# A change to a kernel

A Trainium2 kernel in Tile. Each change is traced through the code before it is run; then its result is given, and at the end why.

## The inputs

From the reference program:

~~~python
D_MODEL = 1024
BATCH = 1
SEQ = 128
DEPTH = 1
DEC_BATCH = 1
DEC_SEQ = 512
PAST_LEN = 128
GRID_W = 64
N_HEADS = 16
N_KV_HEADS = 4
HEAD_DIM = 64
ATT_WIDTH = N_HEADS * HEAD_DIM
KV_WIDTH = N_KV_HEADS * HEAD_DIM
CONV_WIDTH = D_MODEL
CONV_K = 3
D_FF = 2816
Q_BLOCK = 128
ROPE_THETA = 10000.0
AXIS_DIM = HEAD_DIM // 2
N_ADA = 6
EPS = 1e-6
IN_SPLITS = (ATT_WIDTH, KV_WIDTH, KV_WIDTH, CONV_WIDTH, CONV_WIDTH, CONV_WIDTH, D_MODEL, D_MODEL)
IN_WIDTH = 3 * CONV_WIDTH + ATT_WIDTH + 2 * KV_WIDTH + 2 * D_MODEL
kernel_name = "hybrid_diffusion_prefix_gqa_shortconv_step"
_drawn_inputs = setup_inputs
def setup_inputs(seed: int = 0) -> dict:
    key = jax.random.key(seed)
    ks = jax.random.split(key, 24)
    f32 = jnp.float32
    nrm = lambda k, shape, s: (jax.random.normal(k, shape, f32) * s)
    gain = lambda k, shape: 1.0 + 0.05 * jax.random.normal(k, shape, f32)
    return {
        "x_prompt": nrm(ks[0], (BATCH, SEQ, D_MODEL), 1.0),
        "x_sample": nrm(ks[1], (DEC_BATCH, DEC_SEQ, D_MODEL), 1.0),
        "cache_k": nrm(ks[2], (DEC_BATCH, DEPTH, PAST_LEN, N_KV_HEADS, HEAD_DIM), 1.0),
        "cache_v": nrm(ks[3], (DEC_BATCH, DEPTH, PAST_LEN, N_KV_HEADS, HEAD_DIM), 1.0),
        "c": nrm(ks[4], (DEC_BATCH, D_MODEL), 1.0),
        "c_ctx": nrm(ks[5], (D_MODEL,), 1.0),
        "w_ada": nrm(ks[6], (DEPTH, D_MODEL, N_ADA * D_MODEL), 0.5 * D_MODEL ** -0.5),
        "b_ada": nrm(ks[7], (DEPTH, N_ADA * D_MODEL), 0.01),
        "g_pre1": gain(ks[8], (DEPTH, D_MODEL)),
        "g_post1": gain(ks[9], (DEPTH, D_MODEL)),
        "g_pre2": gain(ks[10], (DEPTH, D_MODEL)),
        "g_post2": gain(ks[11], (DEPTH, D_MODEL)),
        "w_in": nrm(ks[12], (DEPTH, D_MODEL, IN_WIDTH), D_MODEL ** -0.5),
        "q_norm": gain(ks[13], (DEPTH, HEAD_DIM)),
        "k_norm": gain(ks[14], (DEPTH, HEAD_DIM)),
        "w_att_out": nrm(ks[15], (DEPTH, ATT_WIDTH, D_MODEL), ATT_WIDTH ** -0.5),
        "conv_w": nrm(ks[16], (DEPTH, CONV_K, CONV_WIDTH), CONV_K ** -0.5),
        "w_conv_out": nrm(ks[17], (DEPTH, CONV_WIDTH, D_MODEL), CONV_WIDTH ** -0.5),
        "w_o": nrm(ks[18], (DEPTH, D_MODEL, D_MODEL), D_MODEL ** -0.5),
        "w_up": nrm(ks[19], (DEPTH, D_MODEL, 2 * D_FF), D_MODEL ** -0.5),
        "conv_ffn": nrm(ks[20], (DEPTH, CONV_K, 2 * D_FF), CONV_K ** -0.5),
        "w_down": nrm(ks[21], (DEPTH, D_FF, D_MODEL), D_FF ** -0.5),
    }
def setup_inputs(seed=0):
    import zlib
    import numpy as np
    out = dict(_drawn_inputs(seed))
    spreads = {}
    factors = {'cache_k': 8.0,
     'cache_v': 8.0,
     'b_ada': 3.529,
     'g_post1': 3.463,
     'g_pre2': 2.903,
     'g_post2': 3.943,
     'q_norm': 8.0}
    for name, (base, spread) in spreads.items():
        noise = np.random.default_rng([zlib.crc32(name.encode()), seed]).standard_normal(out[name].shape)
        drawn = base * np.exp(spread * noise) if base else spread * noise
        out[name] = __import__('jax').numpy.asarray(drawn.astype(out[name].dtype))
    for name, factor in factors.items():
        out[name] = (out[name] * factor).astype(out[name].dtype)
    return out
~~~

## The kernel

This version passes the check below. Parts that the changes do not touch are left out, as marked.

~~~python
import math
from contextlib import ExitStack
import numpy as np
import concourse.bass as bass
import concourse.tile as tile
from concourse import mybir
from concourse.masks import make_identity
from concourse._compat import with_exitstack
F32 = mybir.dt.float32
F32R = mybir.dt.float32r
AF = mybir.ActivationFunctionType
ALU = mybir.AluOpType
AX = mybir.AxisListType
D = 1024
KT = 8
NCTX = 128
NTOK = 640
NT = 5
HD = 64
NH = 16
NKV = 4
DFF = 2816
NJ = DFF // 128
NCOL = 644
HALF = NCOL // 2
NACT = NCOL - 2
NRING = 4
FLAG = 3
DLAG = 4
EPS = 1e-6
# ... lines 31 to 38 stand in the diff
KADD = 1
F_LOAD = 5
F_TAB = 6
XB = 4
# ... lines 43 to 49 stand in the diff
    t = np.arange(n)
    row = (t // gw).astype(np.float32)
    col = (t % gw).astype(np.float32)
    inv = np.power(np.float32(10000.0), -np.arange(0, axis, 2, dtype=np.float32) / np.float32(axis)).astype(np.float32)
    out = np.zeros((n, 2, 2, 2, axis // 2), np.float32)
    for a, pos in enumerate((row, col)):
        ang = (pos[:, None] * inv[None, :]).astype(np.float32)
        c, s = np.cos(ang), np.sin(ang)
        out[:, 0, a, 0] = c
        out[:, 0, a, 1] = c
        out[:, 1, a, 0] = -s
        out[:, 1, a, 1] = s
    return np.ascontiguousarray(out.reshape(4, 128, 2, HD).transpose(1, 0, 2, 3))
@with_exitstack
def trunk_layer(ctx, tc, x_prompt, x_sample, cache_k, cache_v, c, c_ctx, w_ada, b_ada, g_pre1, g_post1, g_pre2,
# ... lines 65 to 67 left out
    V, S, G, PE = nc.vector, nc.scalar, nc.gpsimd, nc.tensor
# ... lines 69 to 77 left out
    const = ctx.enter_context(tc.tile_pool(name="const", bufs=1))
    wp = ctx.enter_context(tc.tile_pool(name="wp", bufs=3))
    ra = ctx.enter_context(tc.tile_pool(name="ra", bufs=1))
# ... lines 81 to 84 left out
    psa = single.enter_context(tc.tile_pool(name="psa", bufs=2, side="right", space=bass.MemoryType.PSUM))
    cnt = [0]
    def nm(s):
        cnt[0] += 1
        return f"{s}_{cnt[0]}"
    def region(pool, tag, shape, dtype, name):
        return pool.tile([128] + shape, dtype, tag=tag, name=name)
    def ps2():
        return ps.tile([128, 1024], F32, tag="s2", name=nm("s2"), bufs=3)
    def ps1():
        return psa.tile([128, 512], F32, tag="s1", name=nm("s1"), bufs=2)
    units = [(w_in, f, 1, O_K, 512) for f in range(KT)]
# ... lines 97 to 103 stand in the diff
        def __init__(self, parts, n):
            self.parts, self.n = parts, n
        def at(self, k, c0=0, cols=None):
            a = k * self.n + c0
            return tuple(x[:, a:a + (self.n if cols is None else cols)] for x in self.parts)
    def split(raw):
        n = raw.shape[1]
        hi = wp.tile([128, 1024], F32R, tag="whi", name=nm("whi"), bufs=3)
        lo = wp.tile([128, 1024], F32R, tag="wlo", name=nm("wlo"), bufs=3)
        S.activation(hi[:, :n], raw, AF.Copy)
# ... lines 114 to 127 stand in the diff
    def next_unit():
        i = state["next"]
        state["next"] += 1
        fetch(i + 3)
        cut_upto(i + 2)
        return state["cut"][i]
    def mm3(out, ah, al, bh, bl, start, stop):
        PE.matmul(out, ah, bh, start=start, stop=False)
        PE.matmul(out, ah, bl, start=False, stop=False)
        PE.matmul(out, al, bh, start=False, stop=stop)
    def gemm_block(out, unit, xh, xl, blk):
        b0, b1 = BLKS[blk]
        for k in range(KT):
            wh, wl = unit.at(k)
            mm3(out[:, OFF + b0:OFF + b1], wh, wl, xh[:, k, b0:b1], xl[:, k, b0:b1], k == 0, k == KT - 1)
    def gemm(xh, xl):
        unit, out = next_unit(), ps2()
        for blk in range(2):
            gemm_block(out, unit, xh, xl, blk)
        return out[:, OFF:OFF + NTOK]
    ident = const.tile([128, 128], F32, name="ident")
    make_identity(nc, ident)
    sel = const.tile([128, 32], F32, name="sel")
# ... lines 151 to 158 stand in the diff
    mod = const.tile([128, 4, 2, KT], F32, name="mod")
    bct = dp.tile([64, 128], F32, name="bct")
    hd = dp.tile([NT, 128, D], F32, name="hd")
    actd = dp.tile([NJ, 128, NACT], F32, name="actd")
    UH = region(ra, "r0", [KT, NTOK], F32R, "UH")
    UL = region(ra, "r1", [KT, NTOK], F32R, "UL")
    def rstd_of(ssq, n, inv, pool):
        var = pool.tile([128, n], F32, tag=f"var{n}", name=nm("var"), bufs=NT)
        r = pool.tile([128, n], F32, tag=f"rstd{n}", name=nm("rstd"), bufs=NT)
        G.tensor_scalar(out=var, in0=ssq, scalar1=inv, scalar2=EPS, op0=ALU.mult, op1=ALU.add)
        G.tensor_tensor(out=r, in0=var, in1=mhalf[:, :n], op=ALU.pow)
# ... lines 170 to 204 stand in the diff
        mrow = pool.tile([64, 128], F32, tag="mrow", name=nm("mrow"), bufs=1)
        V.tensor_copy(mrow[0:m, :], pt[0:m, 0:128])
        nc.sync.dma_start(bct[i0 * 2 * KT:i0 * 2 * KT + m, :], mrow[0:m, :])
    atts = ExitStack()
    kvp_ = atts.enter_context(tc.tile_pool(name="kv", bufs=1))
    with tc.tile_pool(name="pro", bufs=2) as pro:
        warm = pro.tile([128, 1], F32, name="warm", bufs=1)
        S.activation(warm, mhalf[:, 0:1], AF.Silu)
        wps = ps1()
        for _ in range(WARM):
            PE.transpose(wps[:, 0:128], ident, ident)
        def load_rows(srcs, eng):
# ... lines 217 to 223 left out
        rows1 = load_rows((c[0:1, :], c_ctx.unsqueeze(0), b_ada.unsqueeze(0), g_pre1), nc.scalar)
        araws = {}
        def ada_loads(f):
            araws[f] = []
            for o in (D, 0):
                raw = pro.tile([128, 1024], F32, tag="araw", name=nm("araw"), bufs=4)
                ada_load(raw, o + f * 128)
                araws[f].append(raw)
        XT = region(ra, "r3", [NT, D], F32, "XT")
        for t in range(NT):
            nc.sync.dma_start(XT[:, t, :], xrows(t))
        ada_loads(0)
# ... lines 236 to 243 stand in the diff
                                op0=ALU.add)
        xT = region(ra, "r2", [KT, NTOK], F32, "xT")
        xns = []
        for t in range(NT):
            xt = XT[:, t, :]
            xn = pro.tile([128, D], F32, tag="xn", name=nm("xn"), bufs=XB)
            junk = pro.tile([128, D], F32, tag="junk", name=nm("junk"), bufs=1)
            ssq = pro.tile([128, 1], F32, tag="ssq", name=nm("ssq"), bufs=NT)
            S.activation(junk, xt, AF.Square, accum_out=ssq)
            r = rstd_of(ssq, 1, 1.0 / D, pro)
            V.tensor_scalar(out=xn, in0=xt, scalar1=r, scalar2=None, op0=ALU.mult)
            p = ps2()
            for k in range(KT):
                PE.transpose(p[:, k * 128:(k + 1) * 128], xn[:, k * 128:(k + 1) * 128], ident)
            src = p.rearrange("p (k c) -> p k c", c=128)
            dst = xT[:, :, t * 128:(t + 1) * 128]
# ... lines 260 to 288 left out
        def kv_mm(f, ts, unit):
            for t in ts:
                sl = slice(t * 128, (t + 1) * 128)
# ... lines 292 to 294 left out
        KH = kvp_.tile([128, NKV, NTOK], F32R, name="KH")
        KL = kvp_.tile([128, NKV, NTOK], F32R, name="KL")
        KCH = kvp_.tile([128, NKV, 128], F32R, name="KCH")
        KCL = kvp_.tile([128, NKV, 128], F32R, name="KCL")
        VV = kvp_.tile([128, 6, 256], F32, name="VV")
        def turn(x, idn):
# ... lines 301 to 304 left out
        def k_turn(t, kd):
            p = turn(kd, ident)
            c0 = 0 if t in (0, 5) else t * 128
# ... lines 308 to 311 left out
        for f in range(KT):
# ... lines 313 to 321 left out
            if f == F_LOAD:
# ... lines 323 to 330 left out
                both = [kvp_.tile([128, 9, HD], F32, name=x) for x in ("tabq", "tabk")]
                gains = [x[:, 8:9, :] for x in both]
                tabs = [x[:, 0:8, :].rearrange("p (t s) d -> p t s d", s=2) for x in both]
                for gain, src in zip(gains, (q_norm, k_norm)):
                    nc.sync.dma_start(gain[:, 0, :], src.broadcast_to((128, HD)))
            if f == F_TAB:
                V.tensor_scalar(out=gains[0], in0=gains[0], scalar1=HD ** -0.5, scalar2=None, op0=ALU.mult)
                for i in range(2):
                    for a in range(2):
                        V.tensor_tensor(out=tabs[i][:, :, 0, a * 32:a * 32 + 32], in0=rt[:, :, 0, a * 32:a * 32 + 32],
                                        in1=gains[i][:, :, a * 32:a * 32 + 32].broadcast_to((128, 4, 32)), op=ALU.mult)
                        for hf in range(2):
                            d0, s0 = a * 32 + hf * 16, a * 32 + (1 - hf) * 16
                            V.tensor_tensor(out=tabs[i][:, :, 1, d0:d0 + 16], in0=rt[:, :, 1, d0:d0 + 16],
                                            in1=gains[i][:, :, s0:s0 + 16].broadcast_to((128, 4, 16)), op=ALU.mult)
            if f == F_TAB:
                k_turn(5, ck)
                ptr = ps1()
                PE.transpose(ptr[:, 0:48], rows2, ident[0:48, 0:48])
                V.tensor_copy(feat[:, 72:120], ptr[:, 0:48])
                V.tensor_scalar(out=feat[:, F_POST1:F_POST2 + KT], in0=feat[:, F_POST1:F_POST2 + KT], scalar1=D ** 0.5, scalar2=None,
                                op0=ALU.mult)
    AH = region(ra, "r2", [KT, NTOK], F32R, "AH")
    AL = region(ra, "r3", [KT, NTOK], F32R, "AL")
# ... lines 355 to 391 stand in the diff
                PE.transpose(p[:, i * 128:(i + 1) * 128], qfs[g, t][:, 2 * i:2 * i + 2].rearrange("p h d -> p (h d)"), ident)
# ... lines 393 to 408 stand in the diff
            if t < 3:
                room = at.tile([128, 5, 256], F32, tag="PT", name=nm("room"), bufs=3)
                kf, tm = (room[:, i, :].rearrange("p (h d) -> p h d", d=HD) for i in range(2))
                kd = room[:, 2:4, :].rearrange("p a (b s d) -> p (a b) s d", s=2, d=HD)
            else:
                room = wide([128, 2, NKV, HD], "room")
                kf, tm = room[:, 0], room[:, 1]
                kd = wide([128, NKV, 2, HD], "room")
            rk = at.tile([128, 4], F32, tag="rk", name=nm("rk"), bufs=NT)
            rotated(kvp[t][:, 0:256], t, 1, kf, tm, rk)
            for h in range(NKV):
                S.activation(kd[:, h], kf[:, h:h + 1, :].broadcast_to((128, 2, HD)), AF.Copy, scale=rk[:, h:h + 1])
            if t == 0:
                nc.scalar.dma_start(new_v.rearrange("t h d -> t (h d)"), VV[:, 5, :])
                nc.scalar.dma_start(new_k, kd[:, :, 0, :])
            kds[t] = kd
        for t in range(NT + K_AHEAD):
            if t < NT:
                k_post(t)
            i = t - K_AHEAD
            if i < 0:
# ... lines 430 to 578 stand in the diff
            pools.append(ctx.enter_context(tc.tile_pool(name="pb", bufs=1, space=bass.MemoryType.PSUM)))
        return pools[i >= 2].tile([128, 512], F32, tag=f"b{i}", name=nm(f"b{i}"))
    cut, raws, pair, TT = {}, {}, {}, {}
    def hi_of(key, raw, to=None):
        n = raw.shape[1]
        if to is None:
            to = tuple(wp.tile([128, 1024], F32R, tag=x, name=nm(x), bufs=3)[:, :n] for x in ("whi", "wlo"))
        cut[key] = (raw, *to)
        S.activation(to[0], raw, AF.Copy)
    def lo_of(key):
        raw, hi, lo = cut[key]
        V.tensor_tensor(out=lo, in0=raw, in1=hi.bitcast(F32), op=ALU.subtract)
    def block(out, key, half, right, start, stop):
        _, hi, lo = cut[key]
# ... lines 593 to 605 left out
        V.tensor_tensor(out=dst, in0=pair[j][b], in1=pair.pop((j, tag)), op=ALU.add)
    def minus(out, a, b):
        V.tensor_tensor(out=out, in0=a, in1=b, op=ALU.subtract)
    def minus_both(out, a, b):
        V.scalar_tensor_tensor(out=out, in0=a, scalar=-1.0, in1=b, op0=ALU.mult, op1=ALU.subtract)
# ... lines 611 to 615 left out
    MS = WB[:, 2 * NTOK:2 * NTOK + 2048]
    ROWS = [WA[:, i * NTOK:(i + 1) * NTOK] for i in range(4)] + [WB[:, i * NTOK:(i + 1) * NTOK] for i in range(4)]
# ... lines 618 to 626 left out
    def whole(out, name):
        hi, lo = TT["m" + name]
        V.tensor_tensor(out=out, in0=hi.bitcast(F32), in1=lo.bitcast(F32), op=ALU.add)
    def right_of(name, x):
        hi, lo = TT["m" + name]
        S.activation(hi, x, AF.Copy)
        V.tensor_tensor(out=lo, in0=x, in1=hi.bitcast(F32), op=ALU.subtract)
# ... lines 634 to 639 left out
        for h, (b0, b1) in enumerate(BLKS):
# ... lines 641 to 653 left out
    def col_load(key, w, c0):
        raw = raws[key] = raw_tile()
# ... lines 656 to 662 left out
    def msums(m):
        a1, a2 = raws["m", m, 0], raws["m", m, 1]
        s1, s2, s3, s4 = (MS[:, i * 512:(i + 1) * 512] for i in range(4))
        def add(out, a, b):
            V.tensor_tensor(out=out, in0=a, in1=b, op=ALU.add)
        def both():
# ... lines 669 to 671 left out
    def mhi(m, part):
        src = {0: raws["m", m, 0], 1: MS[:, 0:1024], 2: MS[:, 1024:2048], 3: raws["m", m, 1][:, 512:1024]}[part]
# ... lines 674 to 677 left out
    def mix(m, extra):
# ... lines 679 to 681 left out
        def step(x):
# ... lines 683 to 685 left out
        def more(i):
# ... lines 687 to 755 left out
        for out, (b0, b1) in zip(outs, BLKS):
# ... lines 757 to 772 left out
        S.activation(x, x, AF.Sigmoid, scale=sign)
# ... lines 774 to 777 left out
    for m, (x, i) in enumerate(PAIRS):
# ... lines 779 to 781 left out
        before = PAIRS[m - 1] if m else (None, None)
        e, o = 2 * before[1] if m else 0, 2 * before[1] + 1 if m else 0
        if before[0] in ("GA", "GC"):
# ... lines 785 to 790 left out
        elif before[0] == "X":
            c0, c1, y0, y1 = ROWS[:4]
# ... lines 793 to 799 left out
        elif before[0] == "B":
            c0, c1, y0, y1, b0, b1 = ROWS[:6]
# ... lines 802 to 815 left out
    for j in range(KT):
# ... lines 817 to 824 left out
        _, hi, lo = cut["v", j]
        outs = plain_gemm(j + 2, hi, lo, BH, BL)
        sg = ROWS[j]
        for out, (b0, b1) in zip(outs, BLKS):
            times(sg[:, b0:b1], out, sg[:, b0:b1])
        V.tensor_tensor(out=sg, in0=sg, in1=MA[:, j, :], op=ALU.add)
# ... lines 831 to 836 left out
    UFS = [x[:, 0:4 * NCOL].rearrange("p (k c) -> p k c", c=NCOL) for x in r7]
# ... lines 838 to 852 left out
    def right_hi(name, src, a=0, b=HALF):
        S.activation(TT[name][0][:, :, a:b], QUAD[src][:, :, a:b], AF.Copy)
    def right_lo(name, src, a=0, b=HALF):
        V.tensor_tensor(out=TT[name][1][:, :, a:b], in0=QUAD[src][:, :, a:b], in1=TT[name][0][:, :, a:b].bitcast(F32), op=ALU.subtract)
# ... lines 857 to 872 left out
        V.tensor_scalar(out=neg, in0=neg, scalar1=-1.0, scalar2=None, op0=ALU.mult)
# ... lines 874 to 877 left out
        G.tensor_scalar(out=ssq[t][:, 0:1], in0=ssq[t][:, 0:1], scalar1=D * EPS, scalar2=None, op0=ALU.add)
    def scaled(t, i):
        cs = slice(i * 512, (i + 1) * 512)
        V.tensor_tensor(out=TX[:, 2 + t % 2, cs], in0=(PA, PB)[i][t], in1=WR[:, 1 if t == 0 else 0, cs], op=ALU.mult)
# ... lines 882 to 887 left out
        G.tensor_tensor(out=r, in0=r, in1=mhalf[:, 0:1], op=ALU.pow)
# ... lines 889 to 893 left out
        V.scalar_tensor_tensor(out=h, in0=TX[:, 2 + t % 2, :], scalar=roots[t], in1=h, op0=ALU.mult, op1=ALU.add)
# ... lines 895 to 899 left out
        V.tensor_scalar(out=TX[:, t % 2, :], in0=WR[:, 2 + t % 3, :], scalar1=roots[t], scalar2=None, op0=ALU.mult)
        if t + 3 < NT:
            row_load(t + 3)
    turned = {}
# ... lines 904 to 907 left out
    def modulated(t, hf):
        row = 1 if t == 0 else 0
        c0 = 1 if t == 0 else 2 + t * 128
        for k in range(4):
            f = 4 * hf + k
            dst, src = UFS[hf][:, k, c0:c0 + 128], turned[t, hf][:, k * 128:(k + 1) * 128]
# ... lines 914 to 946 left out
        dst = crows(j)[i][:, tok * HALF:(tok + 1) * HALF]
        S.activation(dst, plain_out[j, tok, i], AF.Copy, scale=(1.0, -1.0)[i])
# ... lines 949 to 965 left out
        block(pair[j][b], (j, part), half, RIGHT[x], x in ("A11", "A12", "S1"), True)
# ... lines 967 to 985 left out
        V.tensor_tensor(out=ys[0], in0=ys[0], in1=ys[1], op=ALU.mult)
# ... lines 987 to 993 left out
        V.tensor_tensor(out=parts[1], in0=ys[0], in1=parts[0].bitcast(F32), op=ALU.subtract)
# ... lines 995 to 997 left out
            raw = dn["raw"][q] = raw_tile()
# ... lines 999 to 1005 left out
        hi, lo = (room["wd"][:, i, :] for i in range(2))
        V.tensor_tensor(out=lo, in0=dn["raw"][q], in1=hi.bitcast(F32), op=ALU.subtract)
    def wd_step(pm, t, act, w, start, stop):
        c0 = 0 if t == 0 else 1 + t * 128
# ... lines 1010 to 1020 left out
        pair[j] = tuple(bank(n)[:, 0:HALF] for n in BANKS[j])
# ... lines 1022 to 1092 left out
    for row in (1, 0):
# ... lines 1094 to 1096 left out
        raw = raws["o", q] = raw_tile()
# ... lines 1098 to 1135 left out
        sl = slice(t * 128, (t + 1) * 128)
# ... lines 1137 to 1277 left out
        row = 1 if t == 0 else 0
        cs = slice(n * 512, (n + 1) * 512)
        S.activation(JK[:, t % 2, :], pm, AF.Square, accum_out=ssqs[:, t, n:n + 1])
        V.tensor_tensor(out=EX[:, t, cs], in0=pm, in1=G2[:, row, cs], op=ALU.mult)
        first, second = ssqs[:, t, 0:1], ssqs[:, t, 1:2]
# ... lines 1283 to 1286 left out
        G.tensor_tensor(out=second, in0=second, in1=first, op=ALU.add)
        G.tensor_tensor(out=second, in0=second, in1=mhalf[:, 0:1], op=ALU.pow)
# ... lines 1289 to 1299 left out
    for row in range(2):
# ... lines 1301 to 1357 left out
def kernel(**inputs):
# ... lines 1359 to 1368 left out
    for name, a in arrays.items():
        args.append(nc.dram_tensor(name, a.shape, _mybir.dt.from_np(a.dtype), kind="ExternalInput").ap())
    for i, (shape, dtype) in enumerate(_OUTS):
        dt = _mybir.dt.from_np(_np.dtype(dtype))
        args.append(nc.dram_tensor(f"out_{i}_dram", shape, dt, kind="ExternalOutput").ap())
# ... lines 1374 to 1377 left out
~~~

## The check

Each version is built for the chip and then run in the instruction-level simulator with its race detector on. The run must end, and the outputs must be finite and agree with the reference within bounds. A version can fail by a data race, a semaphore race, a deadlock, NaN or inf, wrong values, a read of memory that it has not written, or a refusal by the build. The simulator fills memory that was never written with NaN and refuses most reads of bytes that still belong to an earlier tile. Tile gives a tile its slot at its first write; tiles of one tag take their slots in the order in which the code first writes them, while other ready work may be reordered; a deadlock over slots is found when the kernel is built.

## Change 1, to the kernel above

~~~diff
--- before.py
+++ after.py
@@ -31,8 +31,6 @@
 O_K, O_V, O_B, O_C, O_X, O_GA, O_GC = 1024, 1280, 1536, 2560, 3584, 4608, 5632
 OFF = 192
 BLKS = ((0, 320), (320, 640))
-LAG = 3
-NPOOL = (0, 1, 2, 3)
 ZB = 4
 Q2 = 2
 K_AHEAD = 2
@@ -43,7 +41,6 @@
 WARM = 20
 ROWS_AT = 2
 EARLY = (2, 4)
-N_LAST = 7 - len(EARLY)
 SEGS = ((0, NCTX), (NCTX, NTOK))
 def rope_tables():
     n, gw, axis = 512, 64, 32
@@ -97,7 +94,7 @@
     units += [(w_in, 4 * i, 4, g * 256, 256) for g in range(NKV) for i in range(2)]
     units += [(w_in, 0, KT, O_GA + j * 128, 128) for j in range(2)] + [(w_att_out, 0, KT, j * 128, 128) for j in range(KT)]
     rest = [(w_down, 2 * q, 2, 512, 512) for q in (NJ // 2 - 2, NJ // 2 - 1, *range(NJ // 2 - 2))]
-    state = {"next": 0, "raw": [], "cut": []}
+    state = {"next": 0, "raw": [], "cut": [], "limit": 10}
     def raw_tile():
         return wp.tile([128, 1024], F32, tag="raw", name=nm("raw"), bufs=3)
     class Unit:
@@ -114,14 +111,14 @@
         V.tensor_tensor(out=lo[:, :n], in0=raw, in1=hi[:, :n].bitcast(F32), op=ALU.subtract)
         return hi, lo
     def fetch(i):
-        while len(state["raw"]) < min(i, len(units)):
+        while len(state["raw"]) < min(i, len(units), state["limit"]):
             w, k0, nk, c0, n = units[len(state["raw"])]
             raw = raw_tile()
             nc.sync.dma_start(raw[:, :nk * n].rearrange("p (k c) -> p k c", c=n),
                               w[k0 * 128:(k0 + nk) * 128, c0:c0 + n].rearrange("(k p) c -> p k c", p=128))
             state["raw"].append(raw)
     def cut_upto(m):
-        while len(state["cut"]) < min(m, len(units)):
+        while len(state["cut"]) < min(m, len(units), state["limit"]):
             w, k0, nk, c0, n = units[len(state["cut"])]
             raw = state["raw"][len(state["cut"])]
             state["cut"].append(Unit(split(raw[:, :nk * n]), n))
@@ -151,8 +148,9 @@
     V.reduce_sum(sel, ident.rearrange("p (j c) -> p c j", c=32), axis=AX.X)
     mhalf = const.tile([128, 8], F32, name="mhalf")
     G.memset(mhalf, -0.5)
-    s32 = const.tile([128, KT, 32], F32, name="s32")
+    s32 = const.tile([128, 32 * KT + 30], F32, name="s32")
     G.memset(s32, 0.0)
+    svec = s32[:, 0:32 * KT].rearrange("p (k c) -> p k c", c=32)
     feat = const.tile([128, 120], F32, name="feat")
     F_B, F_PRE1, F_POST1, F_PRE2, F_POST2, F_CONV = 16, 64, 72, 80, 88, 96
     scsh = const.tile([128, KT, 4], F32, name="scsh")
@@ -170,35 +168,38 @@
         return r
     def ada_load(raw, c0):
         nc.sync.dma_start(raw.rearrange("p (k c) -> p k c", c=128), w_ada[:, c0:c0 + 128].rearrange("(k p) c -> p k c", p=128))
-    def ada_mm(out, raw):
+    def ada_mm(out, raw, row=0, start=True, stop=True):
         for k in range(KT):
             j = 32 * (k % 4)
-            PE.matmul(out[j:j + 32, :], s32[:, k, :], raw[:, k * 128:(k + 1) * 128], start=k < 4, stop=k >= 4, tile_position=(0, j))
-    ada_raw, ada_e = {}, {}
-    def ada2_load(i, make):
-        ada_raw[i] = make()
+            PE.matmul(out[j:j + 32, :], s32[:, 32 * k + 30 - row:32 * k + 62 - row], raw[:, k * 128:(k + 1) * 128], start=start and k < 4,
+                      stop=stop and k >= 4, tile_position=(0, j))
+    ada_raw = {}
+    def ada2_load(i):
+        ada_raw[i] = raw_tile()
         ada_load(ada_raw[i], (2, 4, 3, 5)[i // KT] * D + (i % KT) * 128)
-    def ada2_mm(i, pool):
+    def ada2_mm(i):
+        p = ps1()[:, 0:128]
+        for n in range(2):
+            ada_mm(p, ada_raw[2 * i + n], 2 * ((2 * i + n) % 16), n == 0, n == 1)
+        return p
+    def ada2_keep(i, p, acc):
+        a = acc[:, i // KT * 128:i // KT * 128 + 128]
+        if i % KT == 0:
+            V.tensor_copy(a, p)
+        else:
+            V.tensor_tensor(out=a, in0=a, in1=p, op=ALU.add)
+    def ada2_fold(acc):
         p = ps1()
-        for n in range(2):
-            ada_mm(p[:, n * 128:(n + 1) * 128], ada_raw[2 * i + n])
-        ada_e[i] = pool.tile([128, 256], F32, tag="z", name=nm("e"), bufs=ZB)
-        S.activation(ada_e[i], p[:, 0:256], AF.Copy)
-    def ada2_fold(i):
-        p = ps1()
-        for n in range(2):
-            PE.matmul(p[:, 2 * n:2 * n + 2], ada_e[i][:, n * 128:(n + 1) * 128], sel[:, 0:2], start=True, stop=True)
-        ada2_mod(i, p)
-    def ada2_mod(i, p):
-        for n in range(2):
-            which, f = (2 * i + n) // KT, (2 * i + n) % KT
-            b = F_B + (2, 4, 3, 5)[which] * KT + f
-            if which == 2:
-                V.tensor_scalar(out=mod[:, which, :, f], in0=p[:, 2 * n:2 * n + 2], scalar1=feat[:, b:b + 1], scalar2=None, op0=ALU.add)
-            else:
-                gn = (F_POST1, F_PRE2, None, F_POST2)[which] + f
-                V.tensor_scalar(out=mod[:, which, :, f], in0=p[:, 2 * n:2 * n + 2], scalar1=feat[:, b:b + 1],
-                                scalar2=feat[:, gn:gn + 1], op0=ALU.add, op1=ALU.mult)
+        for i in range(2):
+            PE.matmul(p[:, 32 * i:32 * i + 32], acc[:, i * 128:(i + 1) * 128], sel, start=True, stop=True)
+        for which in range(4):
+            src = p[:, 16 * which:16 * which + 16].rearrange("p (f r) -> p r f", r=2)
+            b = F_B + (2, 4, 3, 5)[which] * KT
+            V.tensor_tensor(out=mod[:, which], in0=src, in1=feat[:, b:b + KT].unsqueeze(1).broadcast_to((128, 2, KT)), op=ALU.add)
+            if which != 2:
+                gn = (F_POST1, F_PRE2, None, F_POST2)[which]
+                V.tensor_tensor(out=mod[:, which], in0=mod[:, which], in1=feat[:, gn:gn + KT].unsqueeze(1).broadcast_to((128, 2, KT)),
+                                op=ALU.mult)
     def mod_rows(i0, n, pool, pt):
         m = n * 2 * KT
         PE.transpose(pt[0:m, 0:128], mod[:, i0:i0 + n].rearrange("p i r f -> p (i r f)"), ident)
@@ -236,8 +237,8 @@
         def features():
             ptr = ps1()
             PE.transpose(ptr[:, 0:72], rows1, ident[0:72, 0:72])
-            S.activation(s32[:, :, 0], ptr[:, 0:8], AF.Silu)
-            S.activation(s32[:, :, 1], ptr[:, 8:16], AF.Silu)
+            S.activation(svec[:, :, 30], ptr[:, 0:8], AF.Silu)
+            S.activation(svec[:, :, 31], ptr[:, 8:16], AF.Silu)
             V.tensor_copy(feat[:, 0:72], ptr[:, 0:72])
             for o in (8, 32):
                 V.tensor_scalar(out=feat[:, F_B + o:F_B + o + 8], in0=feat[:, F_B + o:F_B + o + 8], scalar1=1.0, scalar2=None,
@@ -355,37 +356,47 @@
     with tc.tile_pool(name="att", bufs=2) as at:
         def wide(shape, s="pr"):
             return at.tile(shape, F32, tag="pr", name=nm(s), bufs=4)
-        def rotated(pz, t, i, out, tm, rstd):
+        def rotate(pz, t, i, out, tm):
             z = pz.rearrange("p (h d) -> p h d", d=HD)
             if t == 0:
                 V.tensor_tensor(out=out, in0=z, in1=gains[i].broadcast_to((128, 4, HD)), op=ALU.mult)
-            else:
-                z5, t5 = z.rearrange("p h (a s e) -> p h a s e", a=2, s=2), tm.rearrange("p h (a s e) -> p h a s e", a=2, s=2)
-                sn = tabs[i][:, t - 1, 1, :].rearrange("p (a s e) -> p a s e", a=2, s=2)
-                for hf in range(2):
-                    V.tensor_tensor(out=t5[:, :, :, hf, :], in0=z5[:, :, :, 1 - hf, :],
-                                    in1=sn[:, :, hf, :].unsqueeze(1).broadcast_to((128, 4, 2, 16)), op=ALU.mult)
-                V.tensor_tensor(out=out, in0=z, in1=tabs[i][:, t - 1:t, 0, :].broadcast_to((128, 4, HD)), op=ALU.mult)
-                (V if i == 1 and KADD else G).tensor_tensor(out=out, in0=out, in1=tm, op=ALU.add)
+                return
+            z5, t5 = z.rearrange("p h (a s e) -> p h a s e", a=2, s=2), tm.rearrange("p h (a s e) -> p h a s e", a=2, s=2)
+            sn = tabs[i][:, t - 1, 1, :].rearrange("p (a s e) -> p a s e", a=2, s=2)
+            for hf in range(2):
+                V.tensor_tensor(out=t5[:, :, :, hf, :], in0=z5[:, :, :, 1 - hf, :],
+                                in1=sn[:, :, hf, :].unsqueeze(1).broadcast_to((128, 4, 2, 16)), op=ALU.mult)
+            V.tensor_tensor(out=out, in0=z, in1=tabs[i][:, t - 1:t, 0, :].broadcast_to((128, 4, HD)), op=ALU.mult)
+            (V if i == 1 and KADD else G).tensor_tensor(out=out, in0=out, in1=tm, op=ALU.add)
+        def squares(pz):
             sq = at.tile([128, 4, HD], F32, tag="z", name=nm("sq"), bufs=ZB)
-            S.activation(sq, z, AF.Square)
+            S.activation(sq, pz.rearrange("p (h d) -> p h d", d=HD), AF.Square)
+            return sq
+        def factors(sq, rstd):
             ssq = at.tile([128, 4], F32, tag="ssq", name=nm("ssq"), bufs=NT)
             V.reduce_sum(ssq, sq, axis=AX.X)
             G.tensor_scalar(out=ssq, in0=ssq, scalar1=1.0 / HD, scalar2=EPS, op0=ALU.mult, op1=ALU.add)
             G.tensor_tensor(out=rstd, in0=ssq, in1=mhalf[:, :4], op=ALU.pow)
-        QH, QL, wq, rq, qfs = {}, {}, {}, {}, {}
+        def rotated(pz, t, i, out, tm, rstd):
+            rotate(pz, t, i, out, tm)
+            factors(squares(pz), rstd)
+        QH, QL, rq, qfs = {}, {}, {}, {}
         def q_begin(g):
             rq[g] = at.tile([128, NT, 4], F32, tag="rq", name=nm("rq"), bufs=2)
             QH[g], QL[g] = (at.tile([128, 2, NTOK], F32R, tag=x, name=nm(x), bufs=2) for x in ("QH", "QL"))
-            wq[g] = [next_unit(), next_unit()]
-        def q_mm(g, t):
+        def q_part(pz, g, t, ks):
             sl = slice(t * 128, (t + 1) * 128)
-            pz = (ps2() if g == 0 and t >= Q2 else ps1())[:, 0:256]
-            for k in range(KT):
-                mm3(pz, UH[:, k, sl], UL[:, k, sl], *wq[g][k // 4].at(k % 4), k == 0, k == KT - 1)
+            for k in ks:
+                mm3(pz, UH[:, k, sl], UL[:, k, sl], *state["cut"][KT + 2 * g + k // 4].at(k % 4), k == 0, k == KT - 1)
+        def q_rotate(pz, g, t):
             tm = at.tile([128, 4, HD], F32, tag="z", name=nm("zt"), bufs=ZB)
             qf = qfs[g, t] = at.tile([128, 4, HD], F32, tag="qf", name=nm("qf"), bufs=2)
-            rotated(pz, t, 0, qf, tm, rq[g][:, t, :])
+            rotate(pz, t, 0, qf, tm)
+        def q_mm(g, t):
+            pz = (ps2() if t >= Q2 else ps1())[:, 0:256]
+            q_part(pz, g, t, range(KT))
+            q_rotate(pz, g, t)
+            factors(squares(pz), rq[g][:, t, :])
         def q_turn(g, t):
             p = ps1()
             for i in range(2):
@@ -393,16 +404,40 @@
             src = p[:, 0:256].rearrange("p (i c) -> p i c", i=2)
             qh, ql = (x[g][:, :, t * 128:(t + 1) * 128] for x in (QH, QL))
             S.activation(qh, src, AF.Copy)
-            V.tensor_tensor(out=ql, in0=src, in1=qh.bitcast(F32), op=ALU.subtract)
+            def low():
+                V.tensor_tensor(out=ql, in0=src, in1=qh.bitcast(F32), op=ALU.subtract)
+            return low
         def scores(outs, g, pi, qs, kh, kl, ks):
             for n, (kk, q) in enumerate(((kh, QH[g]), (kl, QH[g]), (kh, QL[g]))):
                 for h in range(2):
                     rows = slice(64 * h, 64 * h + 64)
                     PE.matmul(outs[h], q[rows, pi, qs], kk[rows, g, ks], start=n == 0, stop=n == 2, tile_position=(64 * h, 0))
         q_begin(0)
-        n_ada = 0
-        for i in range(2):
-            ada2_load(i, raw_tile)
+        next_unit()
+        next_unit()
+        acc = at.tile([128, 256], F32, name="acc", bufs=1)
+        ring = [("a", i) for i in range(6)] + [("u", 10), ("u", 11)] + [("a", i) for i in range(6, 14)] + [("u", 12)]
+        ring += [("a", i) for i in (14, 15)] + [("u", 13)] + [("a", i) for i in range(16, 20)] + [("u", 14)]
+        ring += [("a", i) for i in (20, 21)] + [("u", 15)] + [("a", i) for i in range(22, 26)]
+        ring += [("a", i) for i in (26, 27)] + [("u", 16)] + [("a", i) for i in range(28, 32)] + [("u", 17)]
+        at_ring = [0, 0]
+        def ring_load(upto):
+            while at_ring[0] < min(upto, len(ring)):
+                kind, i = ring[at_ring[0]]
+                if kind == "a":
+                    ada2_load(i)
+                else:
+                    state["limit"] = i + 1
+                    fetch(i + 1)
+                at_ring[0] += 1
+        def ring_used(n):
+            at_ring[1] += n
+            ring_load(at_ring[1] + 3)
+        def ada_use(i):
+            p = ada2_mm(i)
+            ring_used(2)
+            return lambda: ada2_keep(i, p, acc)
+        ring_load(2)
         kds = {}
         def k_post(t):
             S.activation(VV[:, 5 if t == 0 else t, :], kvp[t][:, 256:512], AF.Copy)
@@ -430,149 +465,228 @@
                 continue
             q_mm(0, i)
             if i in EARLY:
-                ada2_mm(n_ada, at)
-                for j in range(2 * n_ada + 2, 2 * n_ada + 4):
-                    ada2_load(j, raw_tile)
+                ada_use(EARLY.index(i))()
             k_turn(i, kds[i])
             if i > 0:
-                q_turn(0, i - 1)
-            if i in EARLY:
-                ada2_fold(n_ada)
-                n_ada += 1
-        q_turn(0, NT - 1)
-        PT, prob, both_sc = {}, {}, []
-        def scores_ctx(g):
-            pc = ps2().rearrange("p (h i c) -> p h i c", h=2, c=128)
-            for i in range(2):
-                scores([pc[:, h, i, :] for h in range(2)], g, i, slice(0, 128), KCH, KCL, slice(0, 128))
-            pc4 = pc[:, :, 0:2, :].rearrange("p h i c -> p i h c")
-            mx = at.tile([128, 4], F32, tag="mxc", name=nm("mx"), bufs=1)
-            V.tensor_reduce(out=mx.rearrange("p (i h) -> p i h", h=2), in_=pc4, axis=AX.X, op=ALU.max, negate=True)
-            V.tensor_tensor(out=mx, in0=mx, in1=rq[g][:, 0, :], op=ALU.mult)
-            pr = wide([128, 4, 128])
-            sm = at.tile([128, 4], F32, tag="smc", name=nm("sm"), bufs=1)
-            for h in range(4):
-                S.activation(pr[:, h, :], pc4[:, h // 2, h % 2, :], AF.Exp, bias=mx[:, h:h + 1], scale=rq[g][:, 0, h:h + 1],
-                             accum_out=sm[:, h:h + 1])
-            V.reciprocal(sm, sm)
-            G.tensor_tensor(out=pr, in0=pr, in1=sm.unsqueeze(2).broadcast_to((128, 4, 128)), op=ALU.mult)
-            return pr
-        def scores_lat(g, qh, pi, qi, h):
-            q0 = NCTX + qh * 256 + qi * 128
-            if h == 0:
-                both_sc[:] = [ps2(), ps2()]
-                for b0, b1 in BLKS:
-                    scores([x[:, OFF + b0:OFF + b1] for x in both_sc], g, pi, slice(q0, q0 + 128), KH, KL, slice(b0, b1))
-            sv = both_sc[h][:, OFF:OFF + NTOK]
-            mx = at.tile([128, 1], F32, tag="mx", name=nm("mx"), bufs=4)
-            V.tensor_reduce(out=mx, in_=sv, axis=AX.X, op=ALU.max, negate=True)
-            rs = rq[g][:, 1 + 2 * qh + qi, 2 * pi + h:2 * pi + h + 1]
-            V.tensor_tensor(out=mx, in0=mx, in1=rs, op=ALU.mult)
-            pr = wide([128, NTOK])
-            sm = at.tile([128, 1], F32, tag="sm", name=nm("sm"), bufs=4)
-            S.activation(pr, sv, AF.Exp, bias=mx, scale=rs, accum_out=sm)
-            V.reciprocal(sm, sm)
-            if (2 * pi + h) in NPOOL:
+                q_turn(0, i - 1)()
+        q_turn(0, NT - 1)()
+        fixed = ctx.enter_context(ExitStack())
+        fixed.enter_context(tc.manual_schedule(engines={mybir.EngineType.PE, mybir.EngineType.Activation, mybir.EngineType.DVE}))
+        PT = {}
+        def small(tag, n=1, bufs=4):
+            return at.tile([128, n], F32, tag=tag, name=nm(tag), bufs=bufs)
+        def cut_hi(i):
+            raw = state["raw"][i]
+            hi, lo = (wp.tile([128, 1024], F32R, tag=x, name=nm(x), bufs=3) for x in ("whi", "wlo"))
+            S.activation(hi, raw, AF.Copy)
+            def low():
+                V.tensor_tensor(out=lo, in0=raw, in1=hi.bitcast(F32), op=ALU.subtract)
+                ring_used(1)
+            state["cut"].append(Unit((hi, lo), units[i][4]))
+            return low
+        class Step:
+            def __init__(self, g, place=None):
+                self.g, self.place = g, place
+                self.ctx = place is None
+                self.pr = {}
+                if self.ctx:
+                    p = ps2().rearrange("p (h i c) -> p h i c", h=2, c=128)
+                    for i in range(2):
+                        scores([p[:, h, i, :] for h in range(2)], g, i, slice(0, 128), KCH, KCL, slice(0, 128))
+                    self.sc = p[:, :, 0:2, :].rearrange("p h i c -> p i h c")
+                else:
+                    qh, pi, qi = place
+                    q0 = NCTX + qh * 256 + qi * 128
+                    both = [ps2(), ps2()]
+                    for b0, b1 in BLKS:
+                        scores([x[:, OFF + b0:OFF + b1] for x in both], g, pi, slice(q0, q0 + 128), KH, KL, slice(b0, b1))
+                    self.sc = [x[:, OFF:OFF + NTOK] for x in both]
+            def most(self, h):
+                if self.ctx:
+                    self.mx = small("mxc", 4, 1)
+                    V.tensor_reduce(out=self.mx.rearrange("p (i h) -> p i h", h=2), in_=self.sc, axis=AX.X, op=ALU.max, negate=True)
+                    V.tensor_tensor(out=self.mx, in0=self.mx, in1=rq[self.g][:, 0, :], op=ALU.mult)
+                    return
+                qh, pi, qi = self.place
+                mx = small("mx")
+                V.tensor_reduce(out=mx, in_=self.sc[h], axis=AX.X, op=ALU.max, negate=True)
+                rs = rq[self.g][:, 1 + 2 * qh + qi, 2 * pi + h:2 * pi + h + 1]
+                V.tensor_tensor(out=mx, in0=mx, in1=rs, op=ALU.mult)
+                self.pr[h] = (mx, rs)
+            def exps(self, h):
+                if self.ctx:
+                    pr, self.sm = at.tile([128, 4, 128], F32, tag="pr", name=nm("pr"), bufs=4), small("smc", 4, 1)
+                    for i in range(4):
+                        S.activation(pr[:, i, :], self.sc[:, i // 2, i % 2, :], AF.Exp, bias=self.mx[:, i:i + 1],
+                                     scale=rq[self.g][:, 0, i:i + 1], accum_out=self.sm[:, i:i + 1])
+                    self.pr = pr
+                    return
+                mx, rs = self.pr[h]
+                pr, sm = wide([128, NTOK]), small("sm")
+                S.activation(pr, self.sc[h], AF.Exp, bias=mx, scale=rs, accum_out=sm)
+                self.pr[h] = (pr, sm)
+            def shares(self, h):
+                if self.ctx:
+                    V.reciprocal(self.sm, self.sm)
+                    G.tensor_tensor(out=self.pr, in0=self.pr, in1=self.sm.unsqueeze(2).broadcast_to((128, 4, 128)), op=ALU.mult)
+                    return
+                pr, sm = self.pr[h]
+                V.reciprocal(sm, sm)
                 G.tensor_tensor(out=pr, in0=pr, in1=sm.broadcast_to((128, NTOK)), op=ALU.mult)
-            else:
-                V.tensor_scalar(out=pr, in0=pr, scalar1=sm, scalar2=None, op0=ALU.mult)
-            return pr
-        def stage_a(it):
-            prob[it] = scores_ctx(it[0]) if len(it) == 1 else scores_lat(*it)
-        def stage_b(it):
-            pr = prob.pop(it)
-            p = ps2()
-            if len(it) == 1:
-                for h in range(4):
-                    PE.transpose(p[:, h * 128:(h + 1) * 128], pr[:, h, :], ident)
-                PT[it] = at.tile([128, 4, 128], F32, tag="PT", name=nm("PT"), bufs=3)
-                S.activation(PT[it], p[:, 0:512].rearrange("p (h c) -> p h c", c=128), AF.Copy)
-                return
-            g, qh, pi, qi, h = it
-            for k in range(5):
-                PE.transpose(p[:, k * 128:(k + 1) * 128], pr[:, k * 128:(k + 1) * 128], ident)
-            if qi == 0:
-                PT[g, qh, pi, h] = at.tile([128, 5, 256], F32, tag="PT", name=nm("PT"), bufs=3)
-            src = p[:, 0:640].rearrange("p (k c) -> p k c", c=128)
-            dst = PT[g, qh, pi, h][:, :, qi * 128:(qi + 1) * 128]
-            if h == 0 or qi == 0:
-                S.activation(dst, src, AF.Copy)
-            else:
-                V.tensor_copy(dst, src)
-        def stage_c(it):
-            g = it[0]
+                self.pr[h] = pr
+            def turned(self, h):
+                p = ps2()
+                if self.ctx:
+                    for i in range(4):
+                        PE.transpose(p[:, i * 128:(i + 1) * 128], self.pr[:, i, :], ident)
+                    dst = PT[self.g, "c"] = at.tile([128, 4, 128], F32, tag="PT", name=nm("PT"), bufs=3)
+                    return lambda: S.activation(dst, p[:, 0:512].rearrange("p (h c) -> p h c", c=128), AF.Copy)
+                qh, pi, qi = self.place
+                for k in range(5):
+                    PE.transpose(p[:, k * 128:(k + 1) * 128], self.pr[h][:, k * 128:(k + 1) * 128], ident)
+                if qi == 0:
+                    PT[self.g, qh, pi, h] = at.tile([128, 5, 256], F32, tag="PT", name=nm("PT"), bufs=3)
+                dst = PT[self.g, qh, pi, h][:, :, qi * 128:(qi + 1) * 128]
+                src = p[:, 0:640].rearrange("p (k c) -> p k c", c=128)
+                return lambda v=False: V.tensor_copy(dst, src) if v else S.activation(dst, src, AF.Copy)
+        def values(g, pair=None):
             vcol = slice(g * HD, (g + 1) * HD)
-            if len(it) == 5 and it[3:] != (1, 1):
-                return
             pv = ps1()
-            if len(it) == 1:
+            if pair is None:
+                pt = PT.pop((g, "c"))
                 for h in range(4):
                     o = 64 * (h % 2)
-                    PE.matmul(pv[o:o + 64, (h // 2) * 128:(h // 2) * 128 + 128], VV[:, 5, vcol], PT[it][:, h, :], start=True, stop=True,
+                    PE.matmul(pv[o:o + 64, (h // 2) * 128:(h // 2) * 128 + 128], VV[:, 5, vcol], pt[:, h, :], start=True, stop=True,
                               tile_position=(0, o))
                 dst, lo = AH[:, 2 * g:2 * g + 2, 0:128], AL[:, 2 * g:2 * g + 2, 0:128]
                 src = pv[:, 0:256].rearrange("p (h c) -> p h c", c=128)
             else:
-                g, qh, pi, qi, h = it
+                qh, pi = divmod(pair, 2)
+                pts = [PT.pop((g, qh, pi, h)) for h in range(2)]
                 for k in range(5):
                     for h in (0, 1):
-                        PE.matmul(pv[64 * h:64 * h + 64, 0:256], VV[:, k, vcol], PT[g, qh, pi, h][:, k, :], start=k == 0, stop=k == 4,
+                        PE.matmul(pv[64 * h:64 * h + 64, 0:256], VV[:, k, vcol], pts[h][:, k, :], start=k == 0, stop=k == 4,
                                   tile_position=(0, 64 * h))
                 q0 = NCTX + qh * 256
                 dst, lo = AH[:, 2 * g + pi, q0:q0 + 256], AL[:, 2 * g + pi, q0:q0 + 256]
                 src = pv[:, 0:256]
-            S.activation(dst, src, AF.Copy)
-            V.tensor_tensor(out=lo, in0=src, in1=dst.bitcast(F32), op=ALU.subtract)
-        items = []
+            return (lambda: S.activation(dst, src, AF.Copy),
+                    lambda: V.tensor_tensor(out=lo, in0=src, in1=dst.bitcast(F32), op=ALU.subtract))
+        def gate_part(p, c0, c1, ks):
+            for k in ks:
+                mm3(p, *state["cut"][16].at(k), UH[:, k, c0:c1], UL[:, k, c0:c1], k == 0, k == KT - 1)
+        gate0 = None
+        n_ada, last, after1, after2 = len(EARLY), None, [], []
         for g in range(NKV):
-            items += [(g,)] + [(g, qh, pi, qi, h) for qh in range(2) for pi in range(2) for qi in range(2) for h in range(2)]
-        def ada_at(g, m):
-            step, count = (6, 3) if g + 1 < NKV else (3 if N_LAST < 6 else 2, N_LAST)
-            return {0: 1, 1: 2}.get((m - 1) % step, 0) if 0 < m <= step * count else 0
-        for n, it in enumerate(items):
-            g, m = it[0], n % 17
-            more = g + 1 < NKV
-            if more and m == 0:
+            if g + 1 < NKV:
                 q_begin(g + 1)
-            stage_a(it)
-            if more and m % 3 == 0 and m < 15:
-                q_mm(g + 1, m // 3)
-            if ada_at(g, m) == 1:
-                ada2_mm(n_ada, at)
-                for i in range(2 * n_ada + 2, min(2 * n_ada + 4, 4 * KT)):
-                    ada2_load(i, raw_tile)
-            if n >= LAG:
-                stage_b(items[n - LAG])
-            if n > LAG:
-                stage_c(items[n - LAG - 1])
-            if more and m >= 4 and m % 3 == 1:
-                q_turn(g + 1, (m - 4) // 3)
-            if ada_at(g, m) == 2:
-                ada2_fold(n_ada)
-                n_ada += 1
-        assert 2 * n_ada == 4 * KT
-        first = []
-        for n in range(2):
-            first.append((next_unit(), ps2()))
-        gemm_block(first[0][1], first[0][0], UH, UL, 0)
-        for n in range(LAG):
-            stage_b(items[n - LAG])
-            stage_c(items[n - LAG - 1])
-            if n == 0:
-                gemm_block(first[0][1], first[0][0], UH, UL, 1)
-        gemm_block(first[1][1], first[1][0], UH, UL, 0)
-        stage_c(items[-1])
-        gemm_block(first[1][1], first[1][0], UH, UL, 1)
+            for i in range(9):
+                low1, low2, late_hi = [], [], []
+                st = Step(g) if i == 0 else Step(g, ((i - 1) // 4, (i - 1) // 2 % 2, (i - 1) % 2))
+                turn = {0: (g, 2) if g else None, 2: (g, 3) if g else None, 4: (g, 4) if g else None}.get(i)
+                if g + 1 < NKV and i in (5, 7):
+                    turn = (g + 1, (i - 5) // 2)
+                if turn and i != 2:
+                    low1.append(q_turn(*turn))
+                if i == 2:
+                    hi, lo = values(g)
+                    hi()
+                    low1.append(lo)
+                for h in range(1 if st.ctx else 2):
+                    st.most(h)
+                    st.exps(h)
+                for f in low1:
+                    f()
+                qt = None
+                if g + 1 < NKV and i in (3, 5, 7):
+                    qt = (g + 1, (i - 3) // 2)
+                elif g and i in (0, 2):
+                    qt = (g, 3 + i // 2)
+                blk = (i - 3) // 2 if g + 1 == NKV and i in (3, 5, 7) else None
+                if i in (4, 6, 8) or (i == 1 and g):
+                    hi, lo = values(*((g - 1, 3) if i == 1 else (g, (i - 4) // 2)))
+                    late_hi.append(hi)
+                    low2.append(lo)
+                if qt:
+                    pz = ps1()[:, 0:256]
+                    q_part(pz, *qt, range(4))
+                if blk is not None:
+                    c0, c1 = 256 * blk, min(256 * blk + 256, NTOK)
+                    pz = ps1()[:, 0:c1 - c0]
+                    gate_part(pz, c0, c1, range(4))
+                st.shares(0)
+                for f in after1:
+                    f()
+                if last:
+                    copy = last.turned(0)
+                    if last.ctx:
+                        copy()
+                    else:
+                        copy(qt is None and blk is None)
+                for f in late_hi:
+                    f()
+                if qt:
+                    q_part(pz, *qt, range(4, KT))
+                if blk is not None:
+                    gate_part(pz, c0, c1, range(4, KT))
+                if i in ((0, 2, 4, 6, 8) if g == 0 else (1, 4, 6)):
+                    low2.append(ada_use(n_ada))
+                    n_ada += 1
+                if turn and i == 2:
+                    low2.append(q_turn(*turn))
+                if not st.ctx:
+                    st.shares(1)
+                u = {1: 10 + 2 * g, 2: 11 + 2 * g}.get(i) if g + 1 < NKV else {2: 16, 8: 17}.get(i)
+                if u:
+                    low2.append(cut_hi(u))
+                for f in low2:
+                    f()
+                for f in after2:
+                    f()
+                if last and not last.ctx:
+                    last.turned(1)()
+                after1, after2 = [], []
+                if qt:
+                    def rotation(pz=pz, qt=qt):
+                        q_rotate(pz, *qt)
+                        sq = squares(pz)
+                        after2.append(lambda: factors(sq, rq[qt[0]][:, qt[1], :]))
+                    if i == 2:
+                        after1.append(rotation)
+                    else:
+                        rotation()
+                if blk is not None:
+                    if blk == 0:
+                        gate0 = raw_tile()
+                    S.activation(gate0[:, c0:c1], pz, AF.Copy)
+                last = st
+        assert 2 * n_ada == 4 * KT and at_ring[0] == len(ring)
+        state["limit"], state["next"] = 1 << 20, 18
+        gate1 = ps2()
+        def gate1_part(blk, ks):
+            b0, b1 = BLKS[blk]
+            for k in ks:
+                mm3(gate1[:, OFF + b0:OFF + b1], *state["cut"][17].at(k), UH[:, k, b0:b1], UL[:, k, b0:b1], k == 0, k == KT - 1)
+        fetch(20)
+        gate1_part(0, range(4))
+        ada2_fold(acc)
+        last.turned(0)(True)
+        gate1_part(0, range(4, KT))
+        last.turned(1)()
+        gate1_part(1, range(4))
+        hi, lo = values(NKV - 1, 3)
+        hi()
+        lo()
+        cut_upto(19)
+        gate1_part(1, range(4, KT))
     atts.close()
     rb = ctx.enter_context(tc.tile_pool(name="rb", bufs=1))
     sm_ = ctx.enter_context(tc.tile_pool(name="sm", bufs=2))
     MA = region(rb, "r4", [KT, NTOK], F32, "MA")
-    for i, (_, out) in enumerate(first):
-        S.activation(MA[:, KT - 2 + i, :], out[:, OFF:OFF + NTOK], AF.Sigmoid)
+    S.activation(MA[:, KT - 2, :], gate0[:, 0:NTOK], AF.Sigmoid)
+    S.activation(MA[:, KT - 1, :], gate1[:, OFF:OFF + NTOK], AF.Sigmoid)
     single.close()
     pools = [ctx.enter_context(tc.tile_pool(name="pa", bufs=1, side="right", space=bass.MemoryType.PSUM))]
-    fixed = ctx.enter_context(ExitStack())
-    fixed.enter_context(tc.manual_schedule(engines={mybir.EngineType.PE, mybir.EngineType.Activation, mybir.EngineType.DVE}))
     def bank(i):
         if i >= 2 and len(pools) == 1:
             early.close()
~~~

### Trace

1. The hunks, in order.
 - Constants `LAG`, `NPOOL`, `N_LAST` go. `state` gains `"limit": 10`, which bounds `fetch` and `cut_upto` (tags `raw`, `whi`, `wlo`, 3 slots each).
 - `s32` becomes a flat [128, 286] tile with view `svec`. `ada_mm` takes a window by `row`. `ada2_mm` accumulates two loads in one `s1` bank, `ada2_keep` adds into `acc`, and `ada2_fold` runs once.
 - `features` writes columns 30 and 31 of `svec`.
 - `rotated` is split into `rotate`, `squares`, `factors`. `q_mm` is split, and `q_turn` returns its low half.
 - `ring`, `ring_load`, `ring_used` fix the order of `raw` loads, three ahead.
 - Attention becomes class `Step` with hand-ordered steps under `manual_schedule` for PE, Activation and DVE. `gate0` takes a `raw` tile, `gate1` an `s2` tile.
 - The tail fills `MA` from `gate0` and `gate1`; the old `manual_schedule` entry moves up.

2. `s32` windows. `s32[:, 32 * k + 30 - row:32 * k + 62 - row]` ends at 286 for k=7, row=0, exactly the width. For row=0 it covers 32k+30 to 32k+61; the next vector starts at 32k+62. For row=30 it starts at 32k, after the previous pair at 32k-2 and 32k-1. Only one pair falls in each window, at output rows `row` and `row+1`, and `G.memset(s32, 0.0)` fills the rest. Sound.

3. Accumulation of `ada2_mm`. Starts are set for n=0, k<4, one per quadrant j=0, 32, 64, 96; all others accumulate. The Trainium skill's PSUM page says that `first_mm` clears bits per bank and quadrant, so the four groups are independent. In `ada2_fold`, `p[:, 32*i...]` for i=0, 1 uses two complete single-matmul groups in one bank; the second clears bits, not data. No fault.

4. Units and cuts. Limit 10 leaves raw and cut at 10 after the two `next_unit()` calls (8 and 9). `cut_hi` appends 10 and 11 in g=0, 12 and 13 in g=1, 14 and 15 in g=2, 16 and 17 in g=3 (i=2 and i=8). Each index equals the list length at that time. `whi` for unit 13 replaces unit 10, whose last `q_part(1, t=4)` is earlier in the same step. Unit 17 replaces 14, last read at g=3, i=2. These close.

5. Ring positions. There are 40 entries: 0-5 a0-a5, 6-7 u10 and u11, 8-15 a6-a13, 16 u12, 17-18 a14 and a15, 19 u13, 20-23 a16-a19, 24 u14, 25-26 a20 and a21, 27 u15, 28-31 a22-a25, 32-33 a26 and a27, 34 u16, 35-38 a28-a31, 39 u17. `ring_used` loads up to used+3.
 - First trips: the two EARLY uses give used=4, load to 7 (a5, u10). g=0, i=0 uses a4 and a5: used=6, load to 9.
 - Middle: g=0 ends at used=16 (five ada pairs from i=0, 2, 4, 6, 8 plus two units). g=1 adds 8, giving 24; g=2 ends at 32, load to 35 (through u16).
 - Every use finds its entry already issued.

6. Last group. At g=3, i=1, `ada_use(13)` uses a26 and a27: used=34, load to 37, so a28 and a29 are loaded. At i=2, `cut_hi(16)` and its `low()` make used=35, load to 38, so a30 is loaded. The next ada use is at i=4, from `(1, 4, 6)`. Through i=3 the three `raw` slots are therefore assigned to a28, a29, a30, none consumed.

7. Is a fourth `raw` tile asked for in that interval? At i=3, `blk = (i - 3) // 2` is 0, and the step's end runs `gate0 = raw_tile()` then `S.activation(gate0[:, c0:c1], pz, AF.Copy)`. This first write comes after a30's load in code order, so gate0 cannot take its slot ahead of a30. `bufs=3` is full. The Activation write must wait for a28, a29 or a30 to be released. a28 and a29 are read by PE in `ada2_mm(14)` at i=4; a30 only at i=6.

8. Can PE reach `ada2_mm(14)` while Activation is held at gate0? PE and Activation are both in the `manual_schedule` engine set, taken as written order. The PE order at g=3, i=4:
 - `Step(...)` scores take two `s2` tiles. The step 3 scores and both `turned` tiles were read by Activation or DVE before gate0, so slots exist.
 - `q_turn(3, 4)` takes an `s1` tile. `s1` has two slots, and `pz` of the i=3 gate block holds one, since its reader is the held gate0 copy. `q_turn` gets the other.
 - `values(3, 0)`, from `i in (4, 6, 8)`, asks `pv = ps1()`. Its slot must come from `pz`, read by the held copy, or from `q_turn`'s tile, whose `S.activation(qh, src, AF.Copy)` sits behind gate0 on Activation. Neither is free.
 - `last.turned(0)` and then `ada_use(14)` follow in PE order.

9. The cycle: the gate0 copy waits for a `raw` slot; the slot waits for `ada2_mm(14)` on PE; PE is stopped at the `pv` matmuls, which wait for an `s1` slot; that slot waits for the gate0 copy. Would letting PE run ahead help? The `ada2_mm(14)` output is itself an `s1` tile, first written after `pv` in that tag's order, so it meets the same wait.

10. Could something release a `raw` tile otherwise? u16 is already released by its cut at i=2, and its slot is what a30 needs. No other reader of a28, a29 or a30 exists: `ada_raw` is read only in `ada2_mm`. The cycle stands on every timing.

11. Remaining places. In `rotation`, `after2` is appended during `after1` of the next step and run later in that step, so `rq` is written before use. `acc` is first written whole per half by the `i % KT == 0` copy. `hi` and `lo` of `values` write all of `AH` and `AL`: ctx columns at i=2, pairs at i=4, 6, 8 and next i=1 or the tail. New GpSimd operands `pr` and `sm` are in SBUF. The SBUF total cannot be formed from the printed lines; growth is about 1 KiB for `acc` and 120 bytes for `s32`.

12. Weighing. No refused operand or missing name was found before scheduling. The `gate0` slot wait is certain, and it is met when the build assigns slots. The forecast is a deadlock over `raw` and `s1` at g=3, between the end of step 3 and step 4.

Verdict before the run: it deadlocks (chance of passing: 6 in 100).

### Result

The version deadlocked.

~~~text
DeadlockException: Deadlock detected!
Tile raw_669_3575 (needed by I-3576, InstActivation from kernel.py::661) is waiting for a slot of tag 'raw' of pool 'wp' (bufs=3); all of that tag's slots are held by raw_633_3393, raw_634_3395, raw_651_3484.
Tile s1_679_3608 (needed by I-3609, InstMatmult from kernel.py::568) is waiting for a slot of tag 's1' of pool 'psa' (bufs=2); all of that tag's slots are held by s1_662_3520, s1_672_3591.
If the tiles on a line above must be live at the same time, raise bufs= for their tag or give some of them another tag.
  line 1488, in kernel: with _tile.TileContext(nc, schedule_with_timeline_sim=True) as tc:
~~~

## Trying a fix

Steps 6 to 9 found it: raw_669_3575 is gate0, its slots held by raw_633_3393, raw_634_3395 and raw_651_3484, which are a28, a29, a30; s1_679_3608 is the pv of values, behind s1_662_3520 (the gate pz) and s1_672_3591 (q_turn).

~~~diff
--- before.py
+++ after.py
@@ -433,5 +433,5 @@
         def ring_used(n):
             at_ring[1] += n
-            ring_load(at_ring[1] + 3)
+            ring_load(at_ring[1] + (2 if at_ring[1] > ring.index(("u", 16)) else 3))
         def ada_use(i):
             p = ada2_mm(i)
~~~

After u16 is used the count is 35 and loading stops at 37, so a30 is held back and gate0 takes the slot of u16. Later counts 37 and 39 load a30 and a31, then u17, each before its use. Earlier lookahead stays 3, which a7 needs. No space is added. A second fault in the tail or a left-out part remains the risk. Chance of passing: 80 in 100.

The patched version passed the check.

The pass, in the simulator and not on a chip, confirms that holding a30 back leaves `gate0` a slot, and it shows no second fault in the tail or the left-out parts. The patch cures the fault. It gives up prefetch in the last group: a30 and then u17 are each issued one `ring_used` call later. A tag of its own for `gate0` in `wp` would also remove this wait, at the price of SBUF space; it was not run, and the printed lines do not show that the space is there.

## Why change 1 failed

The deciding rule is Tile's: a slot is taken at first write, in code order within a tag, and comes free only after the last access to its tile, which for the `raw` and `s1` tiles here is a read. `manual_schedule` keeps PE and Activation in written order, so neither can step past its wait. Before the change the two gate results stayed in `s2` tiles, so no long-lived tile shared `raw` with the loads, and attention was not under `manual_schedule`.

On a chip. The build stops while the instructions are being ordered, so no program exists and nothing reaches a chip.

The trace in hindsight. The forecast of a deadlock was right, and steps 6 to 9 decided it. The ring positions recount: 40 entries, used 32 after g=2, then 34 and 35.

Step 11 is false in two places. The first is "`after2` is appended during `after1` of the next step". That holds only for i=2. For i=0, 3, 5 and 7 `rotation()` runs at the end of its own step, and only its `factors` waits for the next step's `after2`. Its finding on `rq` still holds. The second is "New GpSimd operands `pr` and `sm`": the removed lines already multiplied `pr` by `sm` on GpSimd, since `NPOOL` held all four heads. That both are in SBUF stands.

The open doubt on SBUF space in step 11 is settled: the patched version keeps `acc` and the wider `s32` and passed.

To carry over. When a prefetch ring and a long-lived tile share one tag under a fixed engine order, count the ring's unconsumed loads at that tile's first write. If the tag is full, check whether the consumer that would free one of its slots itself waits, for a slot of any tag or for a value, on the waiting write or on something ordered after it.
